# A change to a kernel

A Trainium2 kernel in raw Bass. Each change is traced through the code before it is run; then its result is given, and at the end why.

## The inputs

From the reference program:

~~~python
D_MODEL = 1024
BATCH = 1
SEQ = 512
DEPTH = 1
CHUNK = 64
HEAD_DIM = 64
N_HEADS_FOX = 8
N_HEADS_CHUNK = 8
WIDTH_FOX = N_HEADS_FOX * HEAD_DIM
WIDTH_CHUNK = N_HEADS_CHUNK * HEAD_DIM
LEFT_CHUNKS = 8
BAND_CHUNKS = LEFT_CHUNKS + 1
REL_CLIP = 128
Q_BLOCK = 128
D_FF = 2816
CONV_WIDTH = 3
LN_EPS = 1e-5
N_MOD = 6
PROJ_SIZES = (WIDTH_FOX, WIDTH_FOX, WIDTH_FOX, N_HEADS_FOX,
              WIDTH_CHUNK, WIDTH_CHUNK, WIDTH_CHUNK, D_MODEL, D_MODEL)
PROJ_COLS = sum(PROJ_SIZES)
DEPTH_2 = 2
N_MIXERS = 2
N_META = 16
N_HEADS = 16
QK_NOPE_DIM = 64
QK_ROPE_DIM = 32
QK_HEAD_DIM = QK_NOPE_DIM + QK_ROPE_DIM
V_HEAD_DIM = 64
Q_LORA_RANK = 384
KV_LORA_RANK = 256
ROPE_THETA = 10000.0
POOL_WINDOWS = (2, 4, 8, 16)
N_POOL_GROUPS = len(POOL_WINDOWS)
POOL_GROUP_DIM = D_MODEL // N_POOL_GROUPS
NORM_EPS = 1e-6
N_MLA_LAYERS = len(range(0, DEPTH_2, N_MIXERS))
N_POOL_LAYERS = DEPTH_2 - N_MLA_LAYERS
_drawn_inputs = setup_inputs
def setup_inputs(seed=0):
    out = dict(first_inputs(seed))
    for name, value in second_inputs(seed + 1).items():
        if name != "x":
            out[name + "_2"] = value
    return out
def setup_inputs(seed=0):
    import zlib
    import numpy as np
    out = dict(_drawn_inputs(seed))
    spreads = {}
    factors = {'rel_bias': 2.98, 'conv_b': 5.038, 'b_ada': 2.886, 'ffn_conv_b_2': 5.217}
    for name, (base, spread) in spreads.items():
        noise = np.random.default_rng([zlib.crc32(name.encode()), seed]).standard_normal(out[name].shape)
        drawn = base * np.exp(spread * noise) if base else spread * noise
        out[name] = __import__('jax').numpy.asarray(drawn.astype(out[name].dtype))
    for name, factor in factors.items():
        out[name] = (out[name] * factor).astype(out[name].dtype)
    return out
~~~

## The kernel

This version passes the check below. Parts that the changes do not touch are left out, as marked.

~~~python
from contextlib import ExitStack
import concourse.bass as bass
from concourse import mybir
P = 128
D = 1024
KD = D // P
S1 = 512
META = 16
S2 = S1 + META
H1 = 8
H2 = 16
FF = 2816
# ... lines 13 to 15 left out
NOPE, ROPE = 64, 32
# ... lines 17 to 22 left out
RING = 4
# ... lines 24 to 37 left out
BLK0, _n = {}, 0
for _name, _b, _t in STAGES:
    BLK0[_name] = _n
# ... lines 41 to 54 left out
def tiles_in(name, k, before=None):
# ... lines 56 to 69 left out
ATT = {
# ... lines 71 to 90 left out
def program(nc, xT, meta, stream, ada, vecs, consts, rel, rope, yT):
    with ExitStack() as ctx:
        def sb(name, cols, dt=F32):
            return ctx.enter_context(nc.sbuf_tensor(name, [P, cols], dt))
        def region(*tensors):
            with ExitStack() as over:
                return [over.enter_context(nc.sbuf_tensor(n, [P, c], dt)) for n, c, dt in tensors]
        def sem(name):
            return ctx.enter_context(nc.semaphore(name))
# ... lines 100 to 103 left out
        (work_r,) = region(("work_r", 4 * S2, F32R))
        work = sb("work", 4 * S2)
        RS = sb("RS", S2)
# ... lines 107 to 110 left out
        ones = sb("ones", P)
        ident_bf = sb("ident_bf", P, BF16)
        causal_bf = sb("causal_bf", P, BF16)
        chunk_bf = sb("chunk_bf", P, BF16)
        ident_r = sb("ident_r", P, F32R)
# ... lines 116 to 122 stand in the diff
            ("shift", SHIFT, F32),             ("QK", 16 * S1, F32), ("XC", KD * S2, F32), ("ada_w", 4 * D, F32), ("ada_acc", D, F32))
        (_, QK_, v_raw, q_hi, q_lo, k_hi, k_lo, v_hi, v_lo, db, PT_hi, PT_lo, rel_raw, rel_hi, rel_lo,
         sel_bf, F_bf, F_tmp) = region(
            ("shift_", SHIFT, F32), ("QK_", 16 * S1, F32), ("v_raw", 4 * D, F32), ("q_hi", S1, F32R), ("q_lo", S1, F32R),
            ("k_hi", S1, F32R), ("k_lo", S1, F32R), ("v_hi", 2 * 4 * P, F32R), ("v_lo", 2 * 4 * P, F32R),
            ("db", 2 * P, F32), ("PT_hi", 4 * S1, F32R), ("PT_lo", 4 * S1, F32R),
            ("rel_raw", 2 * 256, F32), ("rel_hi", 2 * 256, F32R), ("rel_lo", 2 * 256, F32R),
            ("sel_bf", 8 * P, BF16), ("F_bf", S1, BF16), ("F_tmp", S1, BF16))
        (O_split, mg_hi, mg_lo, gate, acc) = region(
# ... lines 132 to 141 stand in the diff
            ("v2_lo", 2 * 5 * P, F32R), ("db2", 2 * P, F32), ("PT2_hi", 4 * S2, F32R), ("PT2_lo", 4 * S2, F32R))
        (OQ_lo, OK_hi) = region(("OQ_lo", H2 * S2 - SHIFT, F32R), ("OK_hi", SHIFT + KD * S2, F32R))
        (pool_a, pool_s, pool_c) = region(
            ("pool_a", 2 * S2, F32), ("pool_s", 2 * S2, F32), ("pool_c", 4 * P, F32))
        PS = ctx.enter_context(nc.psum_tensor("PS", [P, 4, 2 * 512], F32))
        w_in = [sem(f"w_in{i}") for i in range(RING)]
        w_hi_ok, w_lo_ok, w_used = sem("w_hi_ok"), sem("w_lo_ok"), sem("w_used")
        full = sem("full")
        free = [sem(f"free{i}") for i in range(4)]
# ... lines 151 to 164 stand in the diff
        o_hi, o_lo = sem("o_hi"), sem("o_lo")
        g_ok, a_ok, m_ok, mh_ok, ml_ok = sem("g_ok"), sem("a_ok"), sem("m_ok"), sem("mh_ok"), sem("ml_ok")
        y_ok, c_ok, s_ok, mid_ok, midh_ok, midl_ok = (
            sem(s) for s in ("y_ok", "c_ok", "s_ok", "mid_ok", "midh_ok", "midl_ok"))
        out_done = sem("out_done")
        def x1(k):
            return X[:, k * S2 + META:(k + 1) * S2]
        def ht(t, k, n=S1):
            return t[:, k * S2:k * S2 + n]
        def v1(name, i):
            c = VEC[name]
            if isinstance(i, int):
                return vec[:, c + i:c + i + 1]
            return vec[:, ds(i + c, 1)]
# ... lines 179 to 187 left out
        def psumT(k, T):
            return psum1(k) if T == S1 else psum2(k)
        def wait_tile(eng, name, bi, i, g=0):
            n, end, _ = BATCH[name][bi]
            if i == n - 1:
                eng.wait_ge(w_used, g * NB[name] + (BLK0[name] + end + 1 + RING))
# ... lines 194 to 201 left out
        class Chain:
            def __init__(self, eng, s):
                self.eng, self.s, self.base, self.k, self.g, self.per = eng, s, 0, 0, None, 0
            def done(self, ins):
                ins.then_inc(self.s, 1)
                self.k += 1
            def wait(self):
                n = self.base + self.k
                self.eng.wait_ge(self.s, n if self.g is None else self.g * self.per + n)
# ... lines 211 to 215 left out
        def over_pairs(eng, pairs, U, step, chain=None, per=0):
# ... lines 217 to 260 left out
        def _(sp):
            sp.dma_start(vec[:, :], vecs).then_inc(cst_in, 16)
            sp.dma_start(ident[:, :], consts[:, 0:P]).then_inc(cst_in, 16)
            sp.dma_start(work[:, 0:2 * P], consts[:, P:]).then_inc(cst_in, 16)
# ... lines 265 to 268 left out
            def load_w(n, slot):
                sp.wait_ge(w_lo_ok, n + 1)
                sp.dma_start(w_raw[:, slot * BLK:(slot + 1) * BLK],
                             stream[ds(n, 1)].rearrange("a p c -> p (a c)")).then_inc(w_in[slot], 16)
            def load_ada(n, slot):
                sp.wait_ge(ada_used, n + 1)
                sp.dma_start(ada_w[:, slot * D:(slot + 1) * D],
                             ada[ds(n, 1)].rearrange("a p c -> p (a c)")).then_inc(ada_in[slot], 16)
            for n in range(4):
                load_ada(n, n)
            for n in range(4):
                load_w(n, n)
            for n in range(4, 12):
                load_ada(n, n % 4)
            for n in range(4, 8):
                load_w(n, n % 4)
            for n in range(12, 20):
# ... lines 286 to 297 stand in the diff
            for n in range(NSTREAM - NSTREAM % 4, NSTREAM):
                load_w(n, n % 4)
            for k in range(KD):
                sp.wait_ge(x_ok, 7 * KD + k + 1)
# ... lines 302 to 305 left out
        def _(pe):
            cnt_ = {"sq": 0, "norm": 0}
            pe.sem_inc(w_used, RING)
# ... lines 309 to 312 left out
            def mm3(out, w_h, w_l, x_h, x_l, cuts, start, stop):
                last = None
                for i, (w, x) in enumerate(((w_l, x_h), (w_h, x_l), (w_h, x_h))):
                    for a, b, c0 in cuts:
                        last = pe.matmul(out[:, c0 + a:c0 + b], w, x[:, a:b], start=start and i == 0,
# ... lines 318 to 321 left out
            def batch(name, bi, g, n, blocks, tiles, kks, cols, x, T, h_ready=None, w_tile=None):
                done = 0
                for bi_, b in enumerate(blocks):
                    slot = (BLK0[name] + b) % RING
                    kk = kks[bi_] if isinstance(kks, tuple) else kks
                    pe.wait_ge(w_lo_ok, n + (b + 1 + RING))
                    for m in range(tiles):
                        if bi_ == 0:
                            begin(name, bi, m, g)
                        for k in range(kk):
# ... lines 332 to 335 left out
                            last = mm3(PS[:, m, :], wtile(w_hi, slot, k, m, cols), wtile(w_lo, slot, k, m, cols),
                                       xh, xl, spans(T), bi_ == 0 and k == 0,
                                       bi_ == len(blocks) - 1 and k == kk - 1)
                        if bi_ == len(blocks) - 1 and m < tiles - 1:
                            last.then_inc(full, 1)
                    last.then_inc(w_used, 1)
                    done += kk
            def norm(n, T, ready, mean, src):
                if mean:
                    for k in range(n):
                        if ready is not None:
                            pe.wait_ge(ready[0], ready[1] + k + 1)
                        for a, b, c0 in spans(T):
                            last = pe.matmul(PS[:, 1, c0 + a:c0 + b], ones[:, :], src(k)[:, a:b],
                                             start=k == 0, stop=k == n - 1)
                    last.then_inc(n_mean, 1)
                if cnt_["norm"]:
                    pe.wait_ge(n_rs, cnt_["norm"])
                cnt_["norm"] += 1
                for k in range(n):
# ... lines 356 to 362 stand in the diff
                return lambda k: (ht(H_hi, k, T), ht(H_lo, k, T))
            def attention(kind):
                tiles, keys, T, pairs, c0, u0, p0 = ATT[kind]
# ... lines 366 to 368 left out
                qh, ql, kh, kl = (q2_hi, q2_lo, k2_hi, k2_lo) if mla else (q_hi, q_lo, k_hi, k_lo)
                vh, vl = (v2_hi, v2_lo) if mla else (v_hi, v_lo)
# ... lines 371 to 404 left out
                def turn_over(p, w):
# ... lines 406 to 410 left out
                    for j in range(i + 1):
                        k0, kn = keys[j]
                        o = 512 * (w % 2) + j * qn
                        last = pe.matmul(PS[0:kn, 2, o:o + qn], pb[0:qn, k0:k0 + kn], d[0:qn, 0:qn],
                                         start=True, stop=True, skip_group_check=True)
                    last.then_inc(pt_full, 1)
                def outputs(p, par, late):
# ... lines 418 to 422 left out
                    for j in range(n):
# ... lines 424 to 432 left out
                        for n_, (l, r) in enumerate(((vl, sh), (vh, sl), (vh, sh))):
                            last = pe.matmul(
# ... lines 435 to 437 left out
                    last.then_inc(pv_done, 1)
# ... lines 439 to 456 left out
            def ada_turn(c):
                pe.wait_ge(ada_used, c * KD + (KD + 4))
                for m in range(KD):
                    last = pe.matmul(PS[:, 3, 512 + m:513 + m], ada_acc[:, m * P:(m + 1) * P], ones[:, 0:1],
                                     start=True, stop=True, skip_group_check=True)
                last.then_inc(ada_mm, 1)
# ... lines 463 to 468 left out
            with pe.Fori(0, 2) as g:
                for b in range(4):
                    slot = (BLK0["v"] + b) % RING
                    pe.wait_ge(w_lo_ok, g * 4 + (BLK0["v"] + b + 1 + RING))
                    for t in range(4):
                        if b == 0:
                            begin("v", 0, t, g)
                        for k in range(2):
# ... lines 477 to 479 left out
                            for j, (l, r) in enumerate(((H_lo, w_hi), (H_hi, w_lo), (H_hi, w_hi))):
                                last = pe.matmul(PS[:, t, 0:512], l[:, hs], r[:, wr],
                                                 start=kt == 0 and j == 0, stop=kt == 7 and j == 2)
                        if b == 3 and t < 3:
                            last.then_inc(full, 1)
                    last.then_inc(w_used, 1)
# ... lines 486 to 525 left out
            pe.wait_ge(n_rs, cnt_["norm"])
            cx = lambda o: (lambda k: (ht(c_hi, o + k, S2), ht(c_lo, o + k, S2)))
            with pe.Fori(0, 2) as g:
                for b in range(4):
                    slot = (BLK0["uq"] + b) % RING
                    pe.wait_ge(w_lo_ok, g * 4 + (BLK0["uq"] + b + 1 + RING))
                    for j in range(2):
                        m = (2 * b + j) % 4
                        begin("uq", b, j, g)
                        for k in range(3):
                            pe.wait_ge(h_ok, 24 + k + 1)
                            xh, xl = cx(0)(k)
                            last = mm3(PS[:, m, :], wtile(w_hi, slot, k, j, 2), wtile(w_lo, slot, k, j, 2),
                                       xh, xl, spans(S2), k == 0, k == 2)
                        last.then_inc(full if j == 0 else w_used, 1)
            pe.wait_ge(h_ok, 29)
            for b in range(2):
                slot = (BLK0["uk"] + b) % RING
                pe.wait_ge(w_lo_ok, BLK0["uk"] + b + 1 + RING)
                for m in range(4):
                    begin("uk", b, m, 0)
                    for k in range(2):
                        xh, xl = cx(3)(k)
                        last = mm3(PS[:, m, :], wtile(w_hi, slot, k, m), wtile(w_lo, slot, k, m),
                                   xh, xl, spans(S2), k == 0, k == 1)
                    if m < 3:
                        last.then_inc(full, 1)
                last.then_inc(w_used, 1)
            for b in range(2):
                slot = (BLK0["uv"] + b) % RING
                pe.wait_ge(w_lo_ok, BLK0["uv"] + b + 1 + RING)
                for t in range(5):
                    begin("uv", b, t, 0)
                    t0 = KEYS2[t][0]
                    for k in range(2):
                        wr = slice(slot * BLK + k * 512, slot * BLK + k * 512 + 512)
                        cs = slice((3 + k) * S2 + t0, (3 + k) * S2 + t0 + P)
                        for j, (l, r) in enumerate(((c_lo, w_hi), (c_hi, w_lo), (c_hi, w_hi))):
                            last = pe.matmul(PS[:, t % 4, 0:512], l[:, cs], r[:, wr],
                                             start=k == 0 and j == 0, stop=k == 1 and j == 2)
                    if t < 4:
                        last.then_inc(full, 1)
                last.then_inc(w_used, 1)
            for k in range(4):
                pe.wait_ge(free[k], FREE0["wo"][k] + 1)
# ... lines 571 to 580 left out
            for b in range(2):
                slot = (BLK0["pool"] + b) % RING
                pe.wait_ge(w_lo_ok, BLK0["pool"] + b + 1 + RING)
                for m in range(4):
                    begin("pool", b, m, 0)
                    grp = m // 2
                    for k in range(2):
# ... lines 588 to 590 left out
                        last = mm3(PS[:, m, :], wtile(w_hi, slot, grp * 2 + k, m % 2, 2),
                                   wtile(w_lo, slot, grp * 2 + k, m % 2, 2), xh, xl, spans(S2), k == 0, k == 1)
                    if m < 3:
                        last.then_inc(full, 1)
                last.then_inc(w_used, 1)
# ... lines 596 to 602 left out
        def _(gp):
            gp.sem_inc(w_lo_ok, RING)
            def lower(n, slot):
                gp.wait_ge(w_hi_ok, n + 1)
                o = slice(slot * BLK, (slot + 1) * BLK)
                gp.tensor_tensor(w_lo[:, o], w_raw[:, o], w_hi[:, o].bitcast(F32), ALU.subtract)\
                  .then_inc(w_lo_ok, 1)
# ... lines 610 to 620 left out
            def split_heads(kind):
                ns, s0 = len(STG[kind]), STG0[kind]
                with gp.Fori(0, ATT[kind][3]) as p:
                    for par in range(2):
                        for j, name in enumerate(STG[kind]):
                            n = s0 + par * ns + j
                            gp.wait_ge(stg_hi, p * (2 * ns) + (n + 1))
                            if par or j:
                                gp.wait_ge(stg_lo, p * (2 * ns) + n)
                            gp.tensor_tensor(head_part(kind, name, par, 0), head_raw(kind, name, p, par),
                                             head_part(kind, name, par, 1).bitcast(F32), ALU.subtract)\
                              .then_inc(stg_lo, 1)
            lower_blocks(0, BLK0["merge"] + RING)
# ... lines 634 to 658 stand in the diff
                act_.preload_act_table_set("natural_log_exp_and_others")
            def copy(out, in_, scale=1.0):
                return act_.activation(out, in_, ACT.Copy, scale=scale)
            def upper(name, b, g=0):
                n = BLK0[name] + b
                slot = n % RING
                per = NB[name] if not isinstance(g, int) else 0
                g = g if per else 0
                act_.wait_ge(w_in[slot], g * (16 * per // RING) + 16 * (n // RING + 1))
                act_.wait_ge(w_used, g * per + (n + 1))
                o = slice(slot * BLK, (slot + 1) * BLK)
                copy(w_hi[:, o], w_raw[:, o]).then_inc(w_hi_ok, 1)
            def stage(name, g=0, take=None):
# ... lines 672 to 678 left out
                while b < NB[name] + RING:
                    upper(name, b, g)
                    b += 1
            def loop(name, turns, take=None, per=0):
                with act_.Fori(0, turns) as g:
                    chain.turn(g, per)
                    stage(name, g, None if take is None else lambda bi: take(g, bi))
                chain.end(turns)
# ... lines 687 to 707 stand in the diff
                    act_.wait_ge(t_ok, cnt_["t"])
                    copy(hi(k), ht(work, k % 2, T)).then_inc(t_hi, 1)
            def attention(kind):
                tiles, keys, T, pairs, c0, u0, p0 = ATT[kind]
# ... lines 712 to 732 left out
                def weights(p, w):
# ... lines 734 to 743 left out
                    copy(dst[:, :].rearrange("p (j t) -> p j t", t=T)[:, 0:nj, q0:q0 + qn],
                         PS[:, 2, po:po + nj * qn].rearrange("p (j t) -> p j t", t=qn)).then_inc(pt_hi, 1)
                def take_out(p):
                    act_.wait_ge(pv_done, p * 4 + (4 * p0 + 6))
                    if mla:
                        copy(OK_hi[:, ds(p * S2 + SHIFT, S2)], PS[:, 3, 256:256 + S2]).then_inc(o_hi, 1)
                    else:
                        o = 8 if kind == "chunk" else 0
                        copy(O_split[:, ds(p * S1 + (o * S1 + SHIFT), S1)], PS[:, 3, 256:256 + S1]).then_inc(o_hi, 1)
# ... lines 753 to 774 left out
            def ffn(up, down, T, layer, mid0, y0, down_take=None, down_per=0):
                def take(g, _):
                    act_.wait_ge(midl_ok, g * 2 + (mid0 + 1))
                    for m in range(4):
                        wait_tile(act_, up, 0, m, g)
                        c = layer * 8 * KF + 4 * m
                        act_.activation(ht(work, m, T), psumT(m, T), ACT.Identity,
                                        bias=v1("conv", g * 16 + (c + 3)), scale=v1("conv", g * 16 + (c + 2)))\
                            .then_inc(y_ok, 1)
                    for j in range(2):
                        wait_out(act_, up, 0, 2 * j, g)
                        act_.activation(ht(work, 2 * j, T), ht(work, 2 * j, T), ACT.Silu).then_inc(s_ok, 1)
                    for j in range(2):
                        act_.wait_ge(mid_ok, g * 2 + (mid0 + j + 1))
                        copy(mid_hi[:, ds((g * 2 + j) * S2, T)], ht(work, 2 * j + 1, T)).then_inc(midh_ok, 1)
# ... lines 790 to 799 left out
            def take_forget(_):
# ... lines 801 to 803 left out
                chain.wait()
                act_.activation(work[0:8, 3 * S2:3 * S2 + S1], work[0:8, 3 * S2:3 * S2 + S1],
                                ACT.Ln, bias=1.0).then_inc(f_ln, 1)
# ... lines 807 to 809 left out
            act_.wait_ge(zero_ok, 4)
# ... lines 811 to 825 left out
                        act_.wait_ge(a_ok, g * 4 + (4 + m + 1))
                        copy(mg_hi[:, ds((g * 4 + m) * S1, S1)], acc[:, m * S1:(m + 1) * S1]).then_inc(mh_ok, 1)
            loop("merge", 2, take_merge)
# ... lines 829 to 838 stand in the diff
            act_.wait_ge(x_in, 32)
            x2 = lambda k: ht(X, k, S2)
            x_new = lambda base: (lambda k: act_.wait_ge(x_ok, base + k + 1))
# ... lines 842 to 844 left out
            norm(3, S2, 1, lambda k: ht(Q2, k, S2), lambda k: wait_out(act_, "dqkv", 0, k))
            split(3, S2, lambda k: ht(c_hi, k, S2))
            norm(2, S2, 1, lambda k: ht(Q2, 3 + k, S2),
                 lambda k: wait_out(act_, "dqkv", k, 3 if k == 0 else 0))
            split(2, S2, lambda k: ht(c_hi, 3 + k, S2))
            def take_uq(g, bi):
                for j in range(2):
                    m = BATCH["uq"][bi][2] + j
                    wait_tile(act_, "uq", bi, j, g)
                    act_.activation(Q2[:, ds((g * 8 + (2 * bi + j)) * S2, S2)], psum2(m), ACT.Copy,
                                    scale=(NOPE + ROPE) ** -0.5).then_inc(q_ok, 1)
            loop("uq", 2, take_uq)
            def take_uk(bi):
                for m in range(4):
                    wait_tile(act_, "uk", bi, m)
                    copy(ht(K2, 4 * bi + m, S2), psum2(m)).then_inc(out_sem("uk", bi, m), 1)
            stage("uk", 0, take_uk)
# ... lines 862 to 872 stand in the diff
                    for m in range(4):
                        wait_tile(act_, name, bi, m, g)
                        copy(m_out[:, ds((g * 4 + m) * S2, S2)], psum2(m)).then_inc(out_sem(name, bi, m), 1)
# ... lines 876 to 879 left out
            loop("wo", 2, take_m("wo"))
            norm(KD, S2, 1, mt, m_ready("wo"))
# ... lines 882 to 887 left out
            def take_pool(bi):
                for m in range(4):
                    wait_tile(act_, "pool", bi, m | 1)
                    act_.activation(ht(m_out, 4 * bi + m, S2), psum2(m), ACT.Copy,
                                    scale=v1("pool_scale", 4 * bi + m)).then_inc(out_sem("pool", bi, m), 1)
            stage("pool", 0, take_pool)
            norm(KD, S2, 1, mt, lambda k: wait_out(act_, "pool", k // 4, k % 4))
            norm(KD, S2, 1, x2, x_new(48))
            split(KD, S2, lambda k: ht(H_hi, k, S2))
            ffn("up_c", "down_c", S2, 2, 2 * KF, 88, take_m("down_c"))
# ... lines 898 to 904 stand in the diff
            v.sem_inc(ada_used, 4)
            v.sem_inc(pt_lo, 2)
            v.sem_inc(o_lo, 1)
# ... lines 908 to 910 left out
            def loop(turns, per, body):
                with v.Fori(0, turns) as g:
                    chain.turn(g, per)
                    body(g)
                chain.end(turns)
            def less_mean(n, T, src, xc):
                cnt_["mean"] += 1
                v.wait_ge(n_mean, cnt_["mean"])
                for k in range(n):
                    v.scalar_tensor_tensor(xc(k), psumT(1, T), -1.0 / (n * P), src(k), ALU.mult, ALU.add)\
                        .then_inc(n_xc, 1)
            def norm(n, T, eps, src=None, xc=None):
# ... lines 923 to 933 stand in the diff
                v.scalar_tensor_tensor(rs, a, 1.5, r0, ALU.add, ALU.mult).then_inc(n_rs, 1)
                v.wait_ge(n_rs, cnt_["r0"])
            def split(n, T, make, hi, lo):
                for k in range(n + 1):
                    if k < n:
                        if k >= 2:
                            v.wait_ge(h_ok, cnt_["hi"])
                        make(k, ht(work, k % 2, T)).then_inc(t_ok, 1)
                    if k:
                        cnt_["hi"] += 1
                        v.wait_ge(t_hi, cnt_["hi"])
                        v.tensor_tensor(lo(k - 1), ht(work, (k - 1) % 2, T), hi(k - 1).bitcast(F32), ALU.subtract)\
                            .then_inc(h_ok, 1)
            v.memset(ones[:, :], 1.0).then_inc(set_up, 1)
            v.memset(F_bf[:, :], 0.0).then_inc(set_up, 1)
            v.wait_ge(cst_in, 48)
            for t, src in ((ident_bf, ident[:, :]), (causal_bf, work[:, 0:P]), (chunk_bf, work[:, P:2 * P]),
                           (ident_r, ident[:, :])):
                v.tensor_copy(t[:, :], src).then_inc(set_up, 1)
# ... lines 953 to 956 left out
            def ada_part(c, g=None, k0=0, k1=KD):
                for k in range(k0, k1):
# ... lines 959 to 964 left out
                    else:
                        v.wait_ge(ada_used, off(n + 4, 8))
                        ins = v.scalar_tensor_tensor(ada_acc[:, :], w, cond[:, k:k + 1], ada_acc[:, :],
                                                     ALU.mult, ALU.add)
                    ins.then_inc(ada_used, 1)
            def ada_out(c, part):
# ... lines 971 to 978 left out
                chain.wait()
# ... lines 980 to 989 left out
            def modulated(src, scale, shift):
                def make(k, out):
                    chain.done(v.tensor_tensor(out, src(k), RS[:, 0:S1], ALU.mult))
                    chain.wait()
# ... lines 994 to 996 left out
            chain.wait()
# ... lines 998 to 1004 left out
            v.scalar_tensor_tensor(fb, fa, -1.0, fa, ALU.mult, ALU.max).then_inc(f_z, 1)
# ... lines 1006 to 1008 left out
            while step < S1:
                chain.wait()
# ... lines 1011 to 1014 left out
            chain.wait()
            chain.done(v.tensor_scalar(fb, fa, -1.0, None, ALU.mult))
            chain.wait()
            chain.done(v.tensor_copy(F_bf[0:8, :], fb))
            chain.wait()
            chain.done(v.tensor_tensor(fa, fb, F_bf[0:8, :], ALU.subtract))
            chain.wait()
            chain.done(v.tensor_copy(F_tmp[0:8, :], fa))
            chain.wait()
            chain.done(v.tensor_copy(F_bf[32:40, :], F_tmp[0:8, :]))
            chain.done(v.tensor_tensor(fb, fa, F_tmp[0:8, :], ALU.subtract))
            chain.wait()
            v.tensor_copy(F_bf[64:72, :], fb).then_inc(f_ok, 1)
            def take_qk(g):
                ada_part(2, g)
                for m in range(4):
                    wait_tile(v, "qk", 0, m, g)
                    v.tensor_scalar(QK[:, ds((g * 4 + m) * S1, S1)], psum1(m), v1("qk_scale", g), None, ALU.mult)\
# ... lines 1033 to 1045 stand in the diff
                U = 2 * nq
                mla = kind == "mla"
                dbuf = db2 if mla else db
                def far(p, par):
                    v.wait_ge(rel_in, p * 32 + 16 * (par + 1))
                    x = rel_raw[:, par * 256:(par + 1) * 256]
                    v.tensor_scalar(x, x, v1("rel_far", p * 2 + par), None, ALU.subtract).then_inc(rel_ok, 1)
                def maximum(p, t):
# ... lines 1054 to 1056 left out
                    v.tensor_reduce(small[0:qn, t % 2:t % 2 + 1], PS[0:qn, t % 2, c0:c0 + ke], AX.X,
                                    ALU.max, negate=True).then_inc(nmax_ok, 1)
                def diagonal(p, w):
# ... lines 1060 to 1064 left out
                    chain.wait()
                    v.tensor_scalar(dbuf[0:qn, (w % 2) * P:(w % 2) * P + qn], ident[0:qn, 0:qn], r, None,
                                    ALU.mult).then_inc(d_ok, 1)
# ... lines 1068 to 1116 left out
            def take_merge(g):
                v.wait_ge(ml_ok, g * 4 + 4)
                for bi in (1, 3):
                    for m in range(4):
# ... lines 1121 to 1125 left out
                        if bi == 3:
                            wait_out(v, "merge", 3, m, g)
                            v.tensor_tensor(am, am, gm, ALU.add).then_inc(a_ok, 1)
# ... lines 1129 to 1133 left out
            loop(2, 0, take_merge)
            def residual(name, part):
                def body(g):
                    for m in range(4):
                        wait_tile(v, name, 0, m, g)
                        w = ht(work, m, S1)
                        v.tensor_scalar(w, psum1(m), modp[:, ds(g * 4 + (part * 8 + m), 1)], None, ALU.mult)\
                            .then_inc(free[m], 1)
                        wait_out(v, name, 0, m, g)
# ... lines 1143 to 1155 stand in the diff
                        for tap in range(2):
                            for m in (2 * j, 2 * j + 1):
                                if tap == 0:
                                    v.wait_ge(y_ok, g * 4 + (y0 + m + 1))
                                elif m == 2 * j:
                                    chain.wait()
                                y, u = ht(work, m, T), psumT(m, T)
                                s = 1 + tap
                                w = v1("conv", g * 16 + (layer * 8 * KF + 4 * m + 1 - tap))
                                ins = v.scalar_tensor_tensor(y[:, s:], u[:, :T - s], w, y[:, s:], ALU.mult, ALU.add)
                                chain.done(ins) if tap == 0 else ins.then_inc(free[m], 1)
                    for j in range(2):
                        v.wait_ge(s_ok, g * 2 + (mid0 + j + 1))
                        wait_out(v, up, 0, 2 * j + 1, g)
                        y = ht(work, 2 * j + 1, T)
                        v.tensor_tensor(y, ht(work, 2 * j, T), y, ALU.mult).then_inc(mid_ok, 1)
                    for j in range(2):
                        v.wait_ge(midh_ok, g * 2 + (mid0 + j + 1))
                        o = (g * 2 + j) * S2
                        v.tensor_tensor(mid_lo[:, ds(o, T)], ht(work, 2 * j + 1, T),
                                        mid_hi[:, ds(o, T)].bitcast(F32), ALU.subtract).then_inc(midl_ok, 1)
# ... lines 1177 to 1189 stand in the diff
                return lambda k, out: v.scalar_tensor_tensor(out, src(k), v1(gain, i0 + k), RS[:, :],
                                                             ALU.mult, ALU.mult)
            def post(gain, i0, x0):
                for k in range(KD):
                    w = ht(work, 2 + k % 2, S2)
                    if k >= 2:
                        v.wait_ge(x_ok, x0 + k - 1)
                    chain.done(v.scalar_tensor_tensor(w, ht(m_out, k, S2), v1(gain, i0 + k), RS[:, :],
                                                      ALU.mult, ALU.mult))
                    chain.wait()
# ... lines 1200 to 1205 stand in the diff
            v.wait_ge(tab_in, 32)
            wait_out(v, "dqkv", 1, 1)
            swap = [(i + ROPE // 2) % ROPE for i in range(ROPE)]
            for r in (slice(32, 64), slice(64, 96)):
                w = ht(K2, 0, S2)[r, :]
                chain.done(v.stream_shuffle(w, kr[r, :], swap))
                chain.wait()
                chain.done(v.tensor_tensor(w, w, sin_t[r, :], ALU.mult))
                chain.done(v.tensor_tensor(kr[r, :], kr[r, :], cos_t[r, :], ALU.mult))
                chain.wait()
                v.tensor_tensor(kr[r, :], kr[r, :], w, ALU.add).then_inc(kr_ok, 1)
# ... lines 1217 to 1224 left out
            def take_uq(g):
                s = (NOPE + ROPE) ** -0.5
                for bi in range(4):
                    for j in range(2):
# ... lines 1229 to 1232 left out
                        chain.wait()
                        v.wait_ge(q_ok, g * 8 + (2 * bi + j + 1))
                        chain.done(v.scalar_tensor_tensor(q, PS[r, m, COL2:COL2 + S2], s, cos_t[r, :], ALU.mult,
                                                          ALU.mult))
                        v.stream_shuffle(w, PS[r, m, COL2:COL2 + S2], swap).then_inc(out_sem("uq", bi, j), 1)
                        wait_out(v, "uq", bi, j, g)
                        chain.done(v.scalar_tensor_tensor(w, w, s, sin_t[r, :], ALU.mult, ALU.mult))
                        chain.wait()
                        chain.done(v.tensor_tensor(q, q, w, ALU.add))
            v.wait_ge(h_ok, cnt_["hi"])
            loop(2, 24, take_uq)
            chain.wait()
            for bi in range(2):
                for t in range(5):
# ... lines 1247 to 1252 stand in the diff
            norm(KD, S2, RMS_EPS)
            split(KD, S2, scaled(x2, "ffn_pre", 0), h2, l2)
            ffn("up_b", S2, 1, 44, KF)
            norm(KD, S2, RMS_EPS)
            post("ffn_post", 0, 40)
            norm(KD, S2, RMS_EPS)
            def pooled(k, out):
                w = POOLS[k // 2]
                a = ht(pool_a, k % 2, S2)
                chain.done(v.scalar_tensor_tensor(a, x2(k), v1("mix_pre", KD + k), RS[:, :], ALU.mult, ALU.mult))
                s, step = a, 1
                bufs = [ht(pool_s, 0, S2), ht(pool_s, 1, S2)]
                while step < w:
                    chain.wait()
# ... lines 1267 to 1273 left out
                chain.wait()
# ... lines 1275 to 1279 left out
                chain.wait()
# ... lines 1281 to 1295 left out
    at = [0]
# ... lines 1297 to 1300 left out
    def cut(m, c0, width, kk=2):
# ... lines 1302 to 1317 left out
        both = np.stack([a, b], 2).reshape(D, 2 * FF)
# ... lines 1319 to 1360 left out
    for name, src in (("mix_pre", "norm_mix_pre_2"), ("mix_post", "norm_mix_post_2"),
                      ("ffn_pre", "norm_ffn_pre_2"), ("ffn_post", "norm_ffn_post_2"),
                      ("q_norm", "mla_q_norm_2"), ("kv_norm", "mla_kv_norm_2"), ("pool_scale", "pool_scale_2")):
# ... lines 1364 to 1370 left out
    for taps, bias in layers:
# ... lines 1372 to 1406 left out
~~~

## The check

Each version is built for the chip and then run in the instruction-level simulator with its race detector on. The run must end, and the outputs must be finite and agree with the reference within bounds. A version can fail by a data race, a semaphore race, a deadlock, NaN or inf, wrong values, a read of memory that it has not written, or a refusal by the build. The simulator fills memory that was never written with NaN and refuses most reads of bytes that still belong to an earlier tile.

## Change 1, to the kernel above

~~~diff
--- before.py
+++ after.py
@@ -116,7 +116,7 @@
         cond = sb("cond", 8)
         small = sb("small", 8)
         (m_out,) = region(("m_out", KD * S2, F32))
-        (v_raw2,) = region(("v_raw2", 5 * D, F32))
+        v_raw2, kr = region(("v_raw2", 5 * D, F32), ("kr", S2, F32))
         H_hi = sb("H_hi", KD * S2, F32R)
         H_lo = sb("H_lo", KD * S2, F32R)
         (_, QK, XC, ada_w, ada_acc) = region(
@@ -132,10 +132,10 @@
             ("O_split", SHIFT + 16 * S1, F32R), ("mg_hi", KD * S1, F32R), ("mg_lo", KD * S1, F32R),
             ("gate", 4 * S1, F32), ("acc", 4 * S1, F32))
         mid_hi, mid_lo = region(("mid_hi", KF * S2, F32R), ("mid_lo", KF * S2, F32R))
-        (Q2, K2, c_hi, c_lo, cos_t, sin_t, kr) = region(
+        (Q2, K2, c_hi, c_lo, cos_t, sin_t) = region(
             ("Q2", H2 * S2, F32), ("K2", KD * S2, F32), ("c_hi", 5 * S2 + C_PAD, F32R),
             ("c_lo", 5 * S2 + C_PAD, F32R),
-            ("cos_t", S2, F32), ("sin_t", S2, F32), ("kr", S2, F32))
+            ("cos_t", S2, F32), ("sin_t", S2, F32))
         (Q2_, K2_, q2_hi, q2_lo, k2_hi, k2_lo, v2_hi, v2_lo, db2, PT2_hi, PT2_lo) = region(
             ("Q2_", H2 * S2, F32), ("K2_", KD * S2, F32), ("q2_hi", 2 * S2, F32R), ("q2_lo", 2 * S2, F32R),
             ("k2_hi", 2 * S2, F32R), ("k2_lo", 2 * S2, F32R), ("v2_hi", 2 * 5 * P, F32R),
@@ -151,14 +151,16 @@
         x_in, cst_in, set_up = sem("x_in"), sem("cst_in"), sem("set_up")
         ada_in = [sem(f"ada_in{i}") for i in range(4)]
         ada_used, ada_mm, cond_ok = sem("ada_used"), sem("ada_mm"), sem("cond_ok")
-        n_mean, n_xc, n_sq, n_sq_used, n_sum, n_r0, n_rs = (
-            sem(s) for s in ("n_mean", "n_xc", "n_sq", "n_sq_used", "n_sum", "n_r0", "n_rs"))
+        n_mean, n_xc, n_sq, n_sq_used, n_ln, n_r0, n_rs = (
+            sem(s) for s in ("n_mean", "n_xc", "n_sq", "n_sq_used", "n_ln", "n_r0", "n_rs"))
         t_ok, t_hi, h_ok = sem("t_ok"), sem("t_hi"), sem("h_ok")
+        xr_ok = sem("xr_ok")
         x_ok = sem("x_ok")
         dve, act, pool = sem("dve_step"), sem("act_step"), sem("pool_step")
         f_z, f_e, f_ln, f_ok = sem("f_z"), sem("f_e"), sem("f_ln"), sem("f_ok")
         q_ok, v_ok = sem("q_ok"), sem("v_ok")
         tab_in, zero_ok, kr_ok, rope_hi = sem("tab_in"), sem("zero_ok"), sem("kr_ok"), sem("rope_hi")
+        rope_lo = sem("rope_lo")
         stg_hi, stg_lo, rel_in, rel_ok = sem("stg_hi"), sem("stg_lo"), sem("rel_in"), sem("rel_ok")
         s_full, nmax_ok, p_ok, d_ok = sem("s_full"), sem("nmax_ok"), sem("p_ok"), sem("d_ok")
         pt_full, pt_hi, pt_lo, pv_done = sem("pt_full"), sem("pt_hi"), sem("pt_lo"), sem("pv_done")
@@ -286,12 +288,12 @@
                 load_ada(n, n % 4)
             with sp.Fori(0, 3) as g:
                 for j in range(4):
-                    load_w(g * 4 + (8 + j), j)
                     for i in (2 * j, 2 * j + 1):
                         load_ada(g * 8 + (20 + i), i % 4)
+                    load_w(g * 4 + (8 + j), j)
             for j in range(4):
+                load_ada(44 + j, j)
                 load_w(20 + j, j)
-                load_ada(44 + j, j)
             with sp.Fori(0, (NSTREAM - 24) // 4) as g:
                 for j in range(4):
                     load_w(g * 4 + (24 + j), j)
@@ -356,7 +358,7 @@
                     cnt_["sq"] += 1
                     pe.wait_ge(n_sq, cnt_["sq"])
                     for a, b, c0 in spans(T):
-                        last = pe.matmul(PS[:, 0, c0 + a:c0 + b], ones[:, :], ht(work, k % 2, T)[:, a:b],
+                        last = pe.matmul(PS[:, 0, c0 + a:c0 + b], ones[:, :], ht(work, k % (4 if mean else 2), T)[:, a:b],
                                          start=k == 0, stop=k == n - 1)
                     last.then_inc(n_sq_used, 1)
             def hx(T):
@@ -634,25 +636,18 @@
             split_heads("fox")
             split_heads("chunk")
             lower_blocks(BLK0["merge"] + RING, BLK0["wo"] + RING)
-            gp.wait_ge(w_used, BLK0["wo"] + RING)
-            gp.memset(k2_hi[:, :].bitcast(F32), 0.0).then_inc(zero_ok, 1)
-            gp.memset(k2_lo[:, :].bitcast(F32), 0.0).then_inc(zero_ok, 1)
+            gp.wait_ge(w_lo_ok, BLK0["wo"] + 2 * RING)
             for par, r in ((0, slice(64, 96)), (1, slice(32, 64))):
                 gp.wait_ge(rope_hi, par + 1)
                 gp.tensor_tensor(k2_lo[r, par * S2:(par + 1) * S2], kr[r, :],
                                  k2_hi[r, par * S2:(par + 1) * S2].bitcast(F32), ALU.subtract)\
-                  .then_inc(zero_ok, 1)
-            gp.wait_ge(zero_ok, 8)
-            gp.memset(v2_hi[:, :].bitcast(F32), 0.0).then_inc(zero_ok, 1)
-            gp.memset(v2_lo[:, :].bitcast(F32), 0.0).then_inc(zero_ok, 1)
-            gp.memset(PT2_hi[:, :].bitcast(F32), 0.0).then_inc(zero_ok, 1)
-            gp.memset(PT2_lo[:, :].bitcast(F32), 0.0).then_inc(zero_ok, 1)
-            gp.wait_ge(zero_ok, 12)
+                  .then_inc(rope_lo, 1)
+            gp.wait_ge(rope_lo, 2)
             split_heads("mla")
             lower_blocks(BLK0["wo"] + RING, NBLK)
         @block.scalar
         def _(act_):
-            cnt_ = {"sq": 0, "xc": 0, "r0": 0, "t": 0}
+            cnt_ = {"sq": 0, "xc": 0, "ln": 0, "t": 0}
             chain = Chain(act_, act)
             act_.sem_inc(p_ok, 2)
             def log_and_exp():
@@ -687,21 +682,27 @@
             def norm(n, T, eps, src, ready, mean=False):
                 if cnt_["t"]:
                     act_.wait_ge(h_ok, cnt_["t"])
+                bufs = 4 if mean else 2
                 for k in range(n):
                     if mean:
                         cnt_["xc"] += 1
                         act_.wait_ge(n_xc, cnt_["xc"])
                     else:
                         ready(k)
-                    if k >= 2:
-                        act_.wait_ge(n_sq_used, cnt_["sq"] - 1)
-                    act_.activation(ht(work, k % 2, T), src(k), ACT.Square).then_inc(n_sq, 1)
+                    if k >= bufs:
+                        act_.wait_ge(n_sq_used, cnt_["sq"] + 1 - bufs)
+                    act_.activation(ht(work, k % bufs, T), src(k), ACT.Square).then_inc(n_sq, 1)
                     cnt_["sq"] += 1
                 act_.wait_ge(n_sq_used, cnt_["sq"])
-                chain.done(act_.activation(ht(work, 2, T), psumT(0, T), ACT.Ln, bias=v1("eps", eps),
-                                           scale=1.0 / (n * P)))
-                chain.wait()
+                cnt_["ln"] += 1
+                act_.activation(ht(work, 2, T), psumT(0, T), ACT.Ln, bias=v1("eps", eps),
+                                scale=1.0 / (n * P)).then_inc(n_ln, 1)
+                act_.wait_ge(n_ln, cnt_["ln"])
                 act_.activation(ht(work, 3, T), ht(work, 2, T), ACT.Exp, scale=-0.5).then_inc(n_r0, 1)
+            def affine(gain, bias, n0):
+                for k in range(KD):
+                    act_.wait_ge(xr_ok, n0 + k + 1)
+                    act_.activation(x1(k), x1(k), ACT.Identity, bias=v1(bias, k), scale=v1(gain, k)).then_inc(x_ok, 1)
             def split(n, T, hi):
                 for k in range(n):
                     cnt_["t"] += 1
@@ -829,10 +830,12 @@
             log_and_exp()
             loop("out", 2)
             norm(KD, S1, 0, x1, None, True)
+            affine("ln1_g", "ln1_b", 0)
             norm(KD, S1, 0, lambda k: ht(XC, k), None, True)
             split(KD, S1, lambda k: ht(H_hi, k))
             ffn("up_a", "down_a", S1, 0, 0, 0)
             norm(KD, S1, 0, x1, None, True)
+            affine("ln2_g", "ln2_b", KD)
             act_.wait_ge(w_used, BLK0["dqkv"] + RING)
             act_.dma_start(cos_t[:, :], rope[0]).then_inc(tab_in, 16)
             act_.dma_start(sin_t[:, :], rope[1]).then_inc(tab_in, 16)
@@ -862,11 +865,11 @@
             stage("uv")
             for k in range(4):
                 act_.wait_ge(free[k], FREE0["wo"][k] + 1)
-            act_.wait_ge(zero_ok, 6)
+            act_.wait_ge(zero_ok, 8)
             act_.wait_ge(kr_ok, 2)
             for par, r in ((0, slice(64, 96)), (1, slice(32, 64))):
                 copy(k2_hi[r, par * S2:(par + 1) * S2], kr[r, :]).then_inc(rope_hi, 1)
-            act_.wait_ge(zero_ok, 12)
+            act_.wait_ge(zero_ok, 10)
             attention("mla")
             def take_m(name):
                 def take(g, bi):
@@ -898,7 +901,7 @@
             norm(KD, S2, 1, mt, m_ready("down_c"))
         @block.vector
         def _(v):
-            cnt_ = {"r0": 0, "mean": 0, "t": 0, "hi": 0, "xc": 0}
+            cnt_ = {"r0": 0, "mean": 0, "hi": 0}
             chain = Chain(v, dve)
             for k in range(4):
                 v.sem_inc(free[k], 1)
@@ -923,11 +926,12 @@
                 if xc is not None:
                     less_mean(n, T, src, xc)
                 cnt_["r0"] += 1
-                v.wait_ge(n_r0, cnt_["r0"])
                 a, b, r0 = ht(work, 0, T), ht(work, 1, T), ht(work, 3, T)
                 rs = RS[:, 0:T]
+                v.wait_ge(n_ln, cnt_["r0"])
+                chain.done(v.tensor_scalar(b, psumT(0, T), 1.0 / (n * P), eps, ALU.mult, ALU.add))
+                v.wait_ge(n_r0, cnt_["r0"])
                 chain.done(v.scalar_tensor_tensor(a, r0, -0.5, r0, ALU.mult, ALU.mult))
-                chain.done(v.tensor_scalar(b, psumT(0, T), 1.0 / (n * P), eps, ALU.mult, ALU.add))
                 chain.wait()
                 chain.done(v.tensor_tensor(a, a, b, ALU.mult))
                 chain.wait()
@@ -1033,13 +1037,14 @@
                         .then_inc(free[m], 1)
                 ada_out(g + 2, g + 2)
             loop(4, 2, take_qk)
-            for t in (v_hi, v_lo, PT_hi, PT_lo):
-                v.memset(t[:, :].bitcast(F32), 0.0).then_inc(zero_ok, 1)
             def take_v(g):
                 for m in range(4):
                     wait_tile(v, "v", 0, m, g)
                     v.tensor_copy(v_raw[:, ds(g * 512 + m * D, 512)], psum1(m)).then_inc(free[m], 1)
-            loop(2, 0, take_v)
+            take_v(0)
+            for t in (v_hi, v_lo, PT_hi, PT_lo):
+                v.memset(t[:, :].bitcast(F32), 0.0).then_inc(zero_ok, 1)
+            take_v(1)
             def attention(kind):
                 tiles, keys, T, pairs, c0, u0, p0 = ATT[kind]
                 nq = len(tiles)
@@ -1143,13 +1148,9 @@
                         x = X[:, ds((g * 4 + m) * S2 + META, S1)]
                         v.scalar_tensor_tensor(x, x, ALPHA, w, ALU.mult, ALU.add).then_inc(x_ok, 1)
                 loop(2, 0, body)
-            def affine(gain, bias):
+            def scaled_x():
                 for k in range(KD):
-                    chain.done(v.tensor_tensor(x1(k), x1(k), RS[:, 0:S1], ALU.mult))
-                for k in range(KD):
-                    if k == 0:
-                        chain.wait()
-                    v.tensor_scalar(x1(k), x1(k), v1(gain, k), v1(bias, k), ALU.mult, ALU.add).then_inc(x_ok, 1)
+                    v.tensor_tensor(x1(k), x1(k), RS[:, 0:S1], ALU.mult).then_inc(xr_ok, 1)
             def ffn(up, T, layer, y0, mid0):
                 def body(g):
                     for j in range(2):
@@ -1177,13 +1178,13 @@
                 loop(11, 4, body)
             residual("out", 2)
             norm(KD, S1, LN_EPS, x1, x1)
-            affine("ln1_g", "ln1_b")
+            scaled_x()
             norm(KD, S1, LN_EPS, x1, lambda k: ht(XC, k))
             split(KD, S1, modulated(lambda k: ht(XC, k), 4, 3), hh, hl)
             ffn("up_a", S1, 0, 0, 0)
             residual("down_a", 5)
             norm(KD, S1, LN_EPS, x1, x1)
-            affine("ln2_g", "ln2_b")
+            scaled_x()
             x2 = lambda k: ht(X, k, S2)
             h2, l2 = (lambda k: ht(H_hi, k, S2)), (lambda k: ht(H_lo, k, S2))
             def scaled(src, gain, i0):
@@ -1200,6 +1201,8 @@
                     v.tensor_tensor(x2(k), x2(k), w, ALU.add).then_inc(x_ok, 1)
             norm(KD, S2, RMS_EPS)
             split(KD, S2, scaled(x2, "mix_pre", 0), h2, l2)
+            for t in (PT2_hi, PT2_lo):
+                v.memset(t[:, :].bitcast(F32), 0.0).then_inc(zero_ok, 1)
             for bi, m, dst in [(0, i, ht(Q2, i, S2)) for i in range(4)] + [(1, 0, ht(Q2, 4, S2)), (1, 1, kr[:, :])]:
                 wait_tile(v, "dqkv", bi, m)
                 v.tensor_copy(dst, psum2(m)).then_inc(out_sem("dqkv", bi, m), 1)
@@ -1247,6 +1250,8 @@
                     wait_tile(v, "uv", bi, t)
                     o = t * D + bi * 512
                     v.tensor_copy(v_raw2[:, o:o + 512], PS[:, t % 4, 0:512]).then_inc(out_sem("uv", bi, t), 1)
+            for t in (k2_hi, k2_lo, v2_hi, v2_lo):
+                v.memset(t[:, :].bitcast(F32), 0.0).then_inc(zero_ok, 1)
             attention("mla")
             norm(KD, S2, RMS_EPS)
             post("mix_post", 0, 32)
~~~

### Trace

1. Hunks in order.
- `kr` moves from the `Q2`/`K2`/`c_*` overlay to the overlay behind `v_raw2`.
- `n_sum` becomes `n_ln`; `xr_ok` and `rope_lo` are new semaphores.
- SP: `load_ada` now precedes `load_w` in two loops.
- PE norm reads `work` slot `k % 4` when `mean`.
- Pool: six memsets go; the `k2_lo` rope subtracts increment `rope_lo`.
- ACT norm: four square buffers when `mean`; Ln increments `n_ln`; new `affine` on ACT.
- ACT `zero_ok` waits go 6→8 and 12→10.
- DVE norm: `b` is computed after `n_ln`. `take_v` is unrolled around the fox memsets. `affine` becomes `scaled_x`.
- DVE: `PT2_*` memsets before the dqkv takes; `k2_*`, `v2_*` memsets after uv.

2. Does `kr` hit live bytes? `region` closes its stack, so `m_out`, `v_raw2`+`kr` and `H_hi` share a base. In fp32 columns: `m_out` 0–4224, `v_raw2` 0–5120, `kr` 5120–5648, `H_hi` 0–4224, `H_lo` 4224–8448. So `kr` lies on `H_lo` columns 896–1424, and the footprint does not grow. The write is the copy for `(1, 1, kr[:, :])`, after `wait_tile(v, "dqkv", 1, 1)`. The ranks 384+256 and one rope tile make six tiles, so this is the last tile of the last batch, and PE has read all of H. The Trainium skill's TensorE page says matmuls complete in program order.

3. Who overwrites `kr`? uq, uk and uv read `c_*`; `v_raw2` stops at 5120. `H_lo` is next written by the `ffn_pre` split, after `attention("mla")`. Pool's read of `kr` precedes `split_heads("mla")`, whose `stg_lo` feeds attention. Closed by that chain.

4. Do the memsets destroy live data? After Q2+K2 (12672), relative offsets are: `k2_hi` 2112, `k2_lo` 3168, `v2_hi` 4224, `v2_lo` 5504–6784, `PT2_hi` 7040–9152, `PT2_lo` to 11264. `c_hi` starts at 0; `c_lo`, `cos_t`, `sin_t` end at 6336+2·C_PAD. C_PAD is left out; the last uv slice overruns by 112, and with that value `sin_t` ends at 6560, under 7040.
- `PT2_*` absolute 19712–23936 overlaps `mid_lo` (11616–23232). The DVE has passed `residual("down_a", 5)`, whose last `wait_tile` waits on `w_used`, so PE has finished with it.
- `k2`/`v2` overlap `c_*`, `cos_t` and `sin_t`. The last uv tile waits `w_used`, so PE's `c` reads are over; the DVE's table reads ended with `chain.wait()` after `loop(2, 24, take_uq)`. The moved `kr` is why `v2_lo` may now be cleared before the rope copies.

5. `zero_ok` by hand, all on DVE now: fox 4, `PT2` 5–6, `k2` 7–8, `v2` 9–10. ACT waits 8 before writing `k2_hi`, 10 before attention. Pool's `k2_lo` write waits `rope_hi`, which follows ACT's 8, so its memset is ordered. The counts agree.

6. Pool's `gp.wait_ge(w_lo_ok, BLK0["wo"] + 2 * RING)`: initial RING plus blocks up to `BLK0["wo"]+RING` gives exactly that total. By the end of ACT's `stage("uv")` the uppers reach four blocks into wo, so Pool arrives. `rope_lo` reaches 2. No cycle.

7. Fox memsets after `take_v(0)`: could ACT's `wait_ge(zero_ok, 4)` block the weights of v turn 0? The line that uppers v is left out. Even were it behind the wait, stages run `while b < NB[name] + RING`, so the qk loop already uppers v's first four blocks, all that turn 0 needs. The DVE reaches the memsets. `ds` and `wait_tile` accept integers, and the old loop had `per` 0.

8. SP order: can an ada load stall a weight load its consumer needs? `load_ada(20)` needs `ada_used` 21, that is block 16 used, at the start of `take_qk(0)`, after the forget stage; weights 0–7 are loaded. ada 22, 23 come before w9. `load_ada(28)` needs block 24 used in `take_qk(1)`, after qk turn 0, four blocks near the front, while w is loaded through 11. `load_ada(36)`: loaded through 15, turn 1 needed. `load_ada(44)`: loaded through 19, turn 2 needed. STAGES is left out, but slack is several blocks each time.

9. Four square buffers. At count c with k ≥ 4, ACT waits `n_sq_used ≥ c+1-4`, the use of square c-4; with two buffers it is c-1, as before. PE reads `k % 4` under the same `mean`. Slots 2 and 3 were used by residual's `w` and the last norm's Ln and r0. ACT first waits `n_xc`, whose DVE instruction follows those reads, and VectorE is strict FIFO per the Trainium skill. PE has drained all squares before Ln writes slot 2: `act_.wait_ge(n_sq_used, cnt_["sq"])`.

10. PSUM bank 0: ACT's Ln and the DVE's `b` both read it. The Trainium skill's PSUM page counts reads against reads as a collision. `v.wait_ge(n_ln, cnt_["r0"])` waits on Ln's completion, one per norm on both engines. ACT's Exp reads only `work` slot 2, the DVE writes slot 1. Its `a` waits `n_r0`, and the chain wait covers both. PE rewrites bank 0 only after `n_rs`.

11. `affine` on ACT: the DVE multiplies x1 by RS in place after n_rs, when ACT's squares are done; ACT waits `xr_ok` n0+k+1, with n0 0 then 8. Identity with [P,1] bias and scale is already used in ffn. `x_ok` now rises from two engines: is that ordered? ACT's eight follow residual through `xr_ok`. The DVE's next eight, in down_a, need PE results that depend on the second norm. Its DVE `less_mean` waits `n_mean`; the PE's `x_ok` base is in left-out lines, but PE's wait was already cross-engine and totals per stage are unchanged. After ln2, ACT's `x_new` wait precedes its squares, and the DVE's x2 reads follow `n_r0`.

12. RS is rewritten by the next norm only after `scaled_x` on the same queue and `n_mean` behind `x_ok`. The dropped dict keys and `n_sum` are not used in any printed line. Semaphores grow by two only.

13. Weighing: no fault found. The riskiest new access is the `kr` write over `H_lo`, closed by `wait_tile` on the last dqkv tile; next the `x_ok` hand-over, closed by `xr_ok` and the PE dependency. The remaining risk lies in left-out lines. The forecast is a pass.

Verdict before the run: it passes the check (chance of passing: 86 in 100).

### Result

The version passed the check.

## Why change 1 passed

A near version failed with a data race:

~~~text
RaceCondition: Serialization hazard (Pool instruction with Q7 core 4 reading SBUF partitions 64-79 then Pool instruction with Q7 core 0 reading SBUF partitions 64-79): the earlier instruction is Pool instruction #214 and engine Pool is only synchronized with Pool instructions through #210 when the current instruction issues; two Q7 cores both reading, or both writing, the same 16 SBUF partitions at the same time can corrupt data and hang the Pool engine (seen on trn2 hardware). Make the Pool engine wait for the earlier instruction's completion before it issues the current one.
Earlier instruction:
[cut]
~~~

From that version to this one:

~~~diff
--- before.py
+++ after.py
@@ -637,4 +637,5 @@
             split_heads("chunk")
             lower_blocks(BLK0["merge"] + RING, BLK0["wo"] + RING)
+            gp.wait_ge(w_lo_ok, BLK0["wo"] + 2 * RING)
             for par, r in ((0, slice(64, 96)), (1, slice(32, 64))):
                 gp.wait_ge(rope_hi, par + 1)
~~~

The easiest place to break is Pool's first rope subtract, `gp.tensor_tensor(k2_lo[r, ...], kr[r, :], ...)` with `r` = `slice(64, 96)`. Cores are counted from the operand's start, so core 0 reads partitions 64-79. The preceding lowers subtract `w_raw` and `w_hi` over all partitions, so there core 4 reads 64-79.

The near version differs only by lacking `gp.wait_ge(w_lo_ok, BLK0["wo"] + 2 * RING)`. Its message names core 4 then core 0 on 64-79, synchronized only through #210 while the earlier instruction is #214. The gap of four matches RING = 4: likely the lowers of the first four wo blocks, which no PE use has yet covered when `rope_hi` arrives. The message's printed part does not name those lines.

With the wait, Pool's own increments must reach RING + BLK0["wo"] + RING, so every lower has completed. `gp.wait_ge(rope_lo, 2)` then separates the rope subtracts from `split_heads("mla")`.

Before the change, Pool's `k2_hi` and `k2_lo` memsets followed the lowers, and ACT's `zero_ok` wait of 6 (four from DVE, two from Pool) gated `rope_hi`. Each core finishes its shares in order, so that covered the lowers.

The message supplies the two-reader rule; the GPSIMD page says that consecutive Pool instructions are no barrier between cores, and warns only of reading what another core wrote.

The trace in hindsight. The forecast was right. Step 12 is false in one half: the norm after the second `scaled_x` is `norm(KD, S2, RMS_EPS)`, which has no mean, so `n_mean` guards `RS` only after the first; after the second, ACT's `xr_ok` waits and then the DVE's `n_ln` wait guard it. Step 6 decided the right line, but only for arrival: its total of BLK0["wo"] + 2 * RING is correct, yet it never asked what the wait protects, the core 4 against core 0 reads. Step 1 left out both that added wait and the removed `w_used` wait. Steps 4, 7, 8 and 11 leaned on left-out lines (C_PAD, the v upper, STAGES, PE's `x_ok` base). The pass settles for the simulator that the moved `kr`, the memset order, the SP load order and the `x_ok` hand-over raise no fault there; the chip was not run.

To carry over. When Pool work that separated full-partition instructions from ones starting at another partition is removed, check that Pool still waits, directly or through another engine, for the earlier instructions' completion before the first shifted one, even where both only read.
